# A change to a kernel

A Trainium2 kernel in Tile for eight cores. Each change is traced through the code before it is run; then its result is given, and at the end why.

## The reference

~~~python
import math
import jax, jax.numpy as jnp
from jax import lax
import numpy as np
D_MODEL = 1024
BATCH = 1
SEQ = 512
DEPTH = 1
ATTN_HEADS = 8
ATTN_HEAD_DIM = 64
ATTN_WIDTH = ATTN_HEADS * ATTN_HEAD_DIM
GMLP_GROUPS = 8
GMLP_GROUP_DIM = 64
GMLP_WIDTH = GMLP_GROUPS * GMLP_GROUP_DIM
MIX_WIDTH = ATTN_WIDTH + GMLP_WIDTH
IN_COLS = 3 * ATTN_WIDTH + 2 * GMLP_WIDTH
Q_BLOCK = 128
GMLP_CHUNK = 128
PEER_HEADS = 8
PEER_N_KEYS = 128
PEER_N_EXPERTS = PEER_N_KEYS * PEER_N_KEYS
PEER_QUERY_DIM = 256
PEER_HALF = PEER_QUERY_DIM // 2
PEER_TOPK = 16
PEER_TOKEN_BLOCK = 128
PLE_DIM = 256
LN_EPS = 1e-5
DEEPNORM_ALPHA = (2.0 * DEPTH) ** 0.25
DEEPNORM_BETA = (8.0 * DEPTH) ** -0.25
kernel_name = "hybrid_sb_attn_gmlp_peer_deepnorm"
def layer_norm(x, g, b):
    xf = x.astype(jnp.float32)
    mu = jnp.mean(xf, axis=-1, keepdims=True)
    var = jnp.mean(jnp.square(xf - mu), axis=-1, keepdims=True)
    y = (xf - mu) * lax.rsqrt(var + LN_EPS)
    return (y * g.astype(jnp.float32) + b.astype(jnp.float32)).astype(x.dtype)
def rms_norm(x, g):
    xf = x.astype(jnp.float32)
    y = xf * lax.rsqrt(jnp.mean(jnp.square(xf), axis=-1, keepdims=True) + LN_EPS)
    return (y * g.astype(jnp.float32)).astype(x.dtype)
def stick_breaking_attention(q, k, v):
    B, S, H, dh = q.shape
    nb = S // Q_BLOCK
    qh = q.transpose(0, 2, 1, 3)
    kh = k.transpose(0, 2, 1, 3)
    vh = v.transpose(0, 2, 1, 3)
    q_blocks = qh.reshape(B, H, nb, Q_BLOCK, dh).transpose(2, 0, 1, 3, 4)
    starts = jnp.arange(nb, dtype=jnp.int32) * Q_BLOCK
    scale = 1.0 / math.sqrt(dh)
    s_idx = jnp.arange(S, dtype=jnp.int32)
    def block(args):
        qb, start = args
        z = jnp.einsum('bhtd,bhsd->bhts', qb, kh).astype(jnp.float32) * scale
        t_idx = start + jnp.arange(Q_BLOCK, dtype=jnp.int32)
        mask = s_idx[None, :] < t_idx[:, None]
        log_beta = jax.nn.log_sigmoid(z)
        log_1m_beta = jnp.where(mask, jax.nn.log_sigmoid(-z), 0.0)
        suffix = lax.cumsum(log_1m_beta, axis=3, reverse=True) - log_1m_beta
        a = jnp.where(mask, jnp.exp(log_beta + suffix), 0.0)
        return jnp.einsum('bhts,bhsd->bhtd', a.astype(vh.dtype), vh)
    out = lax.map(block, (q_blocks, starts))
    return out.transpose(1, 0, 3, 2, 4).reshape(B, S, H * dh)
def gmlp_spatial_gating(u, v, vn_g, vn_b, w_s, b_s):
    B, S, _ = v.shape
    nc = S // GMLP_CHUNK
    v = layer_norm(v, vn_g, vn_b)
    vc = v.reshape(B, nc, GMLP_CHUNK, GMLP_GROUPS, GMLP_GROUP_DIM)
    causal = jnp.tril(jnp.ones((GMLP_CHUNK, GMLP_CHUNK), dtype=w_s.dtype))
    mixed = jnp.einsum('gts,bcsgd->bctgd', w_s * causal[None], vc)
    mixed = mixed + b_s.T[None, None, :, :, None]
    return u * mixed.reshape(B, S, GMLP_WIDTH)
def peer(x, w_q, sub_keys, u_tab, v_tab):
    B, S, D = x.shape
    q = (x @ w_q).reshape(B, S, PEER_HEADS, 2, PEER_HALF)
    scores = jnp.einsum('bshpk,hpnk->bshpn', q, sub_keys).astype(jnp.float32)
    s1, i1 = lax.top_k(scores[:, :, :, 0, :], PEER_TOPK)
    s2, i2 = lax.top_k(scores[:, :, :, 1, :], PEER_TOPK)
    cand = (s1[..., :, None] + s2[..., None, :]).reshape(B, S, PEER_HEADS, PEER_TOPK * PEER_TOPK)
    top_s, top_c = lax.top_k(cand, PEER_TOPK)
    ia = top_c // PEER_TOPK
    ib = top_c % PEER_TOPK
    ids = (jnp.take_along_axis(i1, ia, axis=-1) * PEER_N_KEYS
           + jnp.take_along_axis(i2, ib, axis=-1))
    gates = jax.nn.softmax(top_s, axis=-1).astype(x.dtype)
    T = B * S
    nblk = T // PEER_TOKEN_BLOCK
    xt = x.reshape(nblk, PEER_TOKEN_BLOCK, D)
    idt = ids.reshape(nblk, PEER_TOKEN_BLOCK, PEER_HEADS, PEER_TOPK)
    gt = gates.reshape(nblk, PEER_TOKEN_BLOCK, PEER_HEADS, PEER_TOPK)
    def block(args):
        xb, idb, gb = args
        ue = jnp.take(u_tab, idb, axis=0)
        h = jnp.einsum('thkd,td->thk', ue, xb)
        act = gb * jax.nn.gelu(h, approximate=False)
        ve = jnp.take(v_tab, idb, axis=0)
        return jnp.einsum('thk,thkd->td', act, ve)
    out = lax.map(block, (xt, idt, gt))
    return out.reshape(B, S, D)
def setup_float32(seed: int = 0) -> dict:
    key = jax.random.key(0)
    ks = jax.random.split(key, 24)
    f32 = jnp.float32
    n = lambda k, shape, s: jax.random.normal(k, shape, f32) * s
    L = DEPTH
    return {
        "x": n(ks[0], (BATCH, SEQ, D_MODEL), 1.0),
        "p": n(ks[1], (DEPTH, BATCH, SEQ, PLE_DIM), 1.0),
        "w_in": n(ks[2], (L, D_MODEL, IN_COLS), D_MODEL ** -0.5),
        "attn_out_g": 1.0 + n(ks[3], (L, ATTN_WIDTH), 0.05),
        "gmlp_vn_g": 1.0 + n(ks[4], (L, GMLP_WIDTH), 0.05),
        "gmlp_vn_b": n(ks[5], (L, GMLP_WIDTH), 0.02),
        "gmlp_ws": n(ks[6], (L, GMLP_GROUPS, GMLP_CHUNK, GMLP_CHUNK), GMLP_CHUNK ** -0.5),
        "gmlp_bs": 1.0 + n(ks[7], (L, GMLP_GROUPS, GMLP_CHUNK), 0.1),
        "gmlp_out_g": 1.0 + n(ks[8], (L, GMLP_WIDTH), 0.05),
        "w_out": n(ks[9], (L, MIX_WIDTH, D_MODEL), MIX_WIDTH ** -0.5 * DEEPNORM_BETA),
        "ln1_g": 1.0 + n(ks[10], (L, D_MODEL), 0.05),
        "ln1_b": n(ks[11], (L, D_MODEL), 0.02),
        "peer_wq": n(ks[12], (L, D_MODEL, PEER_HEADS * PEER_QUERY_DIM), D_MODEL ** -0.5),
        "peer_subkeys": n(ks[13], (L, PEER_HEADS, 2, PEER_N_KEYS, PEER_HALF), PEER_HALF ** -0.5),
        "peer_u": n(ks[14], (L, PEER_N_EXPERTS, D_MODEL), D_MODEL ** -0.5),
        "peer_v": n(ks[15], (L, PEER_N_EXPERTS, D_MODEL), DEEPNORM_BETA),
        "ln2_g": 1.0 + n(ks[16], (L, D_MODEL), 0.05),
        "ln2_b": n(ks[17], (L, D_MODEL), 0.02),
        "ple_wproj": n(ks[18], (L, PLE_DIM, D_MODEL), PLE_DIM ** -0.5 * DEEPNORM_BETA),
        "ple_wgate": n(ks[19], (L, D_MODEL, D_MODEL), D_MODEL ** -0.5),
        "ple_bgate": n(ks[20], (L, D_MODEL), 0.02),
        "ln3_g": 1.0 + n(ks[21], (L, D_MODEL), 0.05),
        "ln3_b": n(ks[22], (L, D_MODEL), 0.02),
    }
def reference_float32(x, p, w_in, attn_out_g, gmlp_vn_g, gmlp_vn_b, gmlp_ws, gmlp_bs, gmlp_out_g, w_out,
              ln1_g, ln1_b, peer_wq, peer_subkeys, peer_u, peer_v, ln2_g, ln2_b,
              ple_wproj, ple_wgate, ple_bgate, ln3_g, ln3_b):
    B, S, D = x.shape
    for i in range(DEPTH):
        h = x @ w_in[i]
        q, k, v, gu, gv = jnp.split(
            h, [ATTN_WIDTH, 2 * ATTN_WIDTH, 3 * ATTN_WIDTH, 3 * ATTN_WIDTH + GMLP_WIDTH], axis=-1)
        hs = (B, S, ATTN_HEADS, ATTN_HEAD_DIM)
        attn = stick_breaking_attention(q.reshape(hs), k.reshape(hs), v.reshape(hs))
        attn = rms_norm(attn, attn_out_g[i])
        gm = gmlp_spatial_gating(jax.nn.gelu(gu, approximate=False), jax.nn.gelu(gv, approximate=False),
                                 gmlp_vn_g[i], gmlp_vn_b[i], gmlp_ws[i], gmlp_bs[i])
        gm = rms_norm(gm, gmlp_out_g[i])
        mix = jnp.concatenate([attn, gm], axis=-1) @ w_out[i]
        x = layer_norm(DEEPNORM_ALPHA * x + mix, ln1_g[i], ln1_b[i])
        ffn = peer(x, peer_wq[i], peer_subkeys[i], peer_u[i], peer_v[i])
        x = layer_norm(DEEPNORM_ALPHA * x + ffn, ln2_g[i], ln2_b[i])
        gate = jax.nn.sigmoid(x @ ple_wgate[i] + ple_bgate[i])
        ple = gate * (p[i] @ ple_wproj[i])
        x = layer_norm(DEEPNORM_ALPHA * x + ple, ln3_g[i], ln3_b[i])
    return x
_drawn_inputs = setup_float32
def setup_float32(seed=0):
    import zlib
    import numpy as np
    out = dict(_drawn_inputs(seed))
    spreads = {}
    factors = {'gmlp_vn_b': 3.793, 'ln2_b': 2.969, 'ple_bgate': 29.207, 'ln3_b': 2.835}
    for name, (base, spread) in spreads.items():
        noise = np.random.default_rng([zlib.crc32(name.encode()), seed]).standard_normal(out[name].shape)
        drawn = base * np.exp(spread * noise) if base else spread * noise
        out[name] = __import__('jax').numpy.asarray(drawn.astype(out[name].dtype))
    for name, factor in factors.items():
        out[name] = (out[name] * factor).astype(out[name].dtype)
    return out
def setup_inputs():
    return {k: jnp.asarray(v).astype(jnp.bfloat16) for k, v in setup_float32(0).items()}
def reference(**inputs):
    out = reference_float32(**{k: v.astype(jnp.float32) for k, v in inputs.items()})
    return jax.tree.map(lambda v: v.astype(jnp.bfloat16), out)
~~~

## The kernel

This version passes the check below. Parts that the changes do not touch are left out, as marked.

~~~python
from concourse import mybir
import concourse.bass as bass
BF = mybir.dt.bfloat16
F32 = mybir.dt.float32
F16 = mybir.dt.float16
I32 = mybir.dt.int32
ALU = mybir.AluOpType
ACT = mybir.ActivationFunctionType
RG = [list(range(8))]
CORES = ("core_a", "core_b", "hbm")
ALPHA = 2.0 ** 0.25
EPS = 1e-5
# ... lines 13 to 31 left out
def _body(tc, nc, ins, out, pid, sb, ps):
    def T(shape, dt, name, **kw):
        return sb.tile(shape, dt, name=name, **kw)
    def P(shape, dt, name, tag, bufs):
        return ps.tile(shape, dt, name=name, tag=tag, bufs=bufs)
    def Z(shape, name, dt=F32):
        return P(shape, dt, name, "z", 4)
    def M(shape, name, dt=F32):
        return P(shape, dt, name, "m", 2)
    def TP(shape, name, dt=BF):
        return P(shape, dt, name, "tp", 2)
    dma = nc.sync.dma_start
    from concourse.masks import make_identity
    idb = T([128, 128], BF, "idb")
# ... lines 46 to 49 left out
    xf = T([128, 4, 1024], BF, "xf", tag="Fr")
    xs = ins["x"][0]
    win = T([128, 8, 8, 64], BF, "win", tag="or")
    w3 = ins["w_in"][0].rearrange("(k p) c -> p k c", p=128)
    def load_x(tt):
        dma(out=xf[:, tt, :], in_=xs[tt * 128:tt * 128 + 128, :])
    def load_win(slot, seg):
        dma(out=win[:, :, slot, :], in_=w3[:, :, bass.ds(pid * 64 + seg * 512, 64)])
# ... lines 58 to 66 left out
    wor = T([128, 8, 1024], BF, "wor", tag="wor")
# ... lines 68 to 76 left out
    vw = [T([128, 8, 1024], BF, f"vw{i}") for i in range(2)]
# ... lines 78 to 87 left out
    bsr = T([1, 128], BF, "bsr")
# ... lines 89 to 94 left out
        for dh in range(2):
            dma(out=x_nat[dh * 64:dh * 64 + 64, :], in_=xs[bass.ds(pid * 64, 64), dh * 512:dh * 512 + 512])
        dma(out=skn[:], in_=ins["peer_subkeys"][0, 0].rearrange("p n k -> n p k"))
# ... lines 98 to 102 left out
    rows = {}
    def load_rows(names):
        for nm, tag in names:
# ... lines 106 to 110 left out
        for nm, tag in names:
# ... lines 112 to 126 left out
    onesel = T([128, 1], BF, "onesel")
    nc.gpsimd.memset(onesel[:], 1.0 / 512)
    ones1 = T([1, 64], BF, "ones1")
    nc.gpsimd.memset(ones1[:], 1.0)
    epst = T([128, 1], F32, "epst")
# ... lines 132 to 140 left out
    iorep = T([128, 128, 16], F16, "iorep", tag="iorep")
    idh = T([128, 128], F16, "idh")
    nc.vector.tensor_copy(idh[:], idb[:])
    pairm = T([128, 128], F32, "pairm")
    for h in range(2):
        sl = slice(h * 64, h * 64 + 64)
        for c in range(2):
            nc.vector.tensor_scalar(out=pairm[sl, c * 64:c * 64 + 64], in0=idb[sl, sl], scalar1=1.0 / 1024, scalar2=None, op0=ALU.mult)
    pair4 = T([128, 128], F32, "pair4")
    for c in range(4):
        sl = slice(c * 32, c * 32 + 32)
# ... lines 152 to 157 stand in the diff
    mixa = T([128, 8, 64], F16, "mixa")
    x1A = [T([128, 8, 4, 64], F16, f"x1A{i}") for i in range(2)]
    keyr = T([64, 8, 48], F16, "keyr")
    with tc.collective(replica_groups=RG, shared_outs=[t[:] for t in [stall, mixg, mixa] + x1A + [keyr]], sems=6) as cc:
        sems = list(cc.sems)
        def send(dst, src, **kw):
            s = sems.pop(0)
            inc = cc.remote_dma_broadcast_einops(dst, src, remote_sem=s, **kw)
            return lambda: cc.wait_inc(s, inc, acquire=[dst])
        pw = M([128, 512], "pw")
# ... lines 168 to 182 stand in the diff
                nc.tensor.matmul(pd[:], warm[:, 0:128], warm[:], start=True, stop=True)
        psA = Z([128, 512], "psA")
        psB = Z([64, 512], "psB")
        for k in range(8):
            nc.tensor.matmul(psA[:], win[:, k, 0:2, :], xT[:, k, :], start=k == 0, stop=k == 7)
        for k in range(8):
            nc.tensor.matmul(psB[:], win[:, k, 2, :], xT[:, k, :], start=k == 0, stop=k == 7)
        gv = T([128, 4, 64], F16, "gv", tag="gv")
        nc.scalar.activation(gv[:], psV[:, :, 64:128], ACT.Gelu)
        vh = T([128, 4, 64], F16, "vh", tag="vh")
        nc.vector.tensor_copy(vh[:], psV[:, :, 0:64])
        gu = T([128, 512], F16, "gu", tag="fs2")
# ... lines 195 to 197 left out
        gsq = T([128, 4, 64], F32, "gsq", tag="e0")
        nc.vector.tensor_mul(gsq[:], gv[:], gv[:])
        nc.vector.tensor_reduce(out=gst[:, :, 0], in_=gv[:], axis=mybir.AxisListType.X, op=ALU.add)
        nc.vector.tensor_reduce(out=gst[:, :, 1], in_=gsq[:], axis=mybir.AxisListType.X, op=ALU.add)
        nc.vector.tensor_scalar(out=qT[0:64], in0=psA[0:64, :], scalar1=0.125, scalar2=None, op0=ALU.mult)
        nc.scalar.activation(gu[64:128, :], psA[64:128, :], ACT.Gelu)
        nc.scalar.preload_act_table(ACT.Softplus)
# ... lines 205 to 211 stand in the diff
        nc.tensor.transpose(pws[:], wsn[:], idb[:])
        pgo = TP([128, 8], "pgo")
        nc.tensor.transpose(pgo[:], gbo[:], idb[0:8, 0:8])
        for half in (1, 0):
            nc.vector.tensor_copy(kT[0:64, half * 256:half * 256 + 256], psB[:, half * 256:half * 256 + 256])
        zt = [None] * 4
        sp = T([128, 4, 512], F16, "sp", tag="gr2")
        for j in (3, 2, 1, 0):
            w = 512 - 128 * j
            z = Z([128, w], f"z{j}")
            nc.tensor.matmul(z[:], kT[0:64, j * 128:j * 128 + 128], qT[0:64, j * 128:], start=True, stop=False, skip_group_check=True)
            nc.tensor.matmul(z[:, 0:128], idb[:], zneg[:], start=False, stop=True, skip_group_check=True)
            zt[j] = z
            nc.scalar.activation(sp[:, j, 0:w], z[:], ACT.Softplus)
        nc.scalar.preload_act_table_set("natural_log_exp_and_others")
# ... lines 227 to 233 stand in the diff
        gmv = T([128, 4, 2], F32, "gmv")
        nc.vector.tensor_scalar(out=gmv[:], in0=gtot[:], scalar1=1.0 / 512, scalar2=None, op0=ALU.mult)
# ... lines 236 to 241 stand in the diff
        nc.vector.tensor_copy(goT[:], pgo[:])
        fold_wos(0, 8)
# ... lines 244 to 250 stand in the diff
        vlh = T([128, 4, 64], F16, "vlh", tag="vlh")
        nc.vector.tensor_add(vlh[:], vln[:], vnb[:].unsqueeze(1).to_broadcast([128, 4, 64]))
        aT = T([128, 4, 512], F16, "aT", tag="gr3")
        psO = M([64, 512], "psO")
        nc.tensor.matmul(psO[:], warm[:, 0:64], warm[:], start=True, stop=False, skip_group_check=True)
        for i in (3, 2, 1, 0):
            w = 512 - 128 * i
            for j in range(3, i - 1, -1):
                wj = 512 - 128 * j
                off = (j - i) * 128
                nc.tensor.matmul(zt[i][:, off:off + wj], (ntri if i == j else none_)[:], sp[:, j, 0:wj], start=False, stop=j == i, skip_group_check=True)
            nc.scalar.activation(aT[:, i, 0:w], zt[i][:], ACT.Exp)
        for i in (3, 2, 1, 0):
            c0 = i * 128
            nc.tensor.matmul(psO[:, c0:], vh[:, i, :], aT[:, i, 0:512 - c0], start=False, stop=i == 0, skip_group_check=True)
        mixO = T([64, 512], F16, "mixO", tag="mixO")
# ... lines 267 to 278 stand in the diff
        psk = TP([128, 2, 128], "psk")
        for pp in range(2):
            nc.tensor.transpose(psk[:, pp, :], skn[:, pp, :], idb[:])
        skT = T([128, 2, 128], BF, "skT", tag="skT")
        nc.vector.tensor_copy(skT[:], psk[:])
        pqs = []
        wqT = T([128, 2, 8, 128], BF, "wqT", tag="oa0")
        for pp in range(2):
            pq = TP([128, 8, 128], "pq")
            for k in range(8):
                nc.tensor.transpose(pq[:, k, :], wqn[:, k, pp * 128:pp * 128 + 128], idb[:])
            pqs.append(pq)
        nc.vector.tensor_copy(wqT[:, 0], pqs[0][:])
        nc.scalar.copy(wqT[:, 1], pqs[1][:])
        pgb = TP([128, 32], "pgb")
        nc.tensor.transpose(pgb[:], gb[:], idb[0:32, 0:32])
        gbT = T([128, 32], F32, "gbT")
# ... lines 296 to 301 stand in the diff
                nc.tensor.transpose(pu[:, k, :], un[a // 8][:, a % 8, k * 128:k * 128 + 128], idb[:])
            return pu
        def ft_ev(a, pu, eng):
            (nc.vector.tensor_copy if eng == 0 else nc.scalar.copy)(un[a // 8][:, a % 8, :], pu[:].rearrange("p k b -> p (k b)"))
# ... lines 306 to 373 stand in the diff
            for c in range(2):
                for dh in range(2):
                    k = dh * 4 + i * 2 + c
                    g, b = gbT[:, k:k + 1], gbT[:, 8 + k:9 + k]
                    if i == 0:
                        nc.vector.tensor_scalar(out=x1T[i][:, 2 * dh + c, :], in0=ptx[i][:, c, dh], scalar1=g, scalar2=b, op0=ALU.mult, op1=ALU.add)
                    else:
                        nc.scalar.activation(x1T[i][:, 2 * dh + c, :], ptx[i][:, c, dh], ACT.Identity, bias=b, scale=g)
            rx.append(send(x1A[i][:], x1T[i][:], repeat="R p c t -> S p R c t"))
# ... lines 383 to 399 stand in the diff
        x1n = T([128, 512], F32, "x1n", tag="yy2")
        nc.gpsimd.tensor_tensor(out=x1n[:], in0=z1[:], in1=rows["ln1_g"][:], op=ALU.mult)
        nc.gpsimd.tensor_tensor(out=x1n[:], in0=x1n[:], in1=rows["ln1_b"][:], op=ALU.add)
        for a in range(16):
            dma(out=vw[a // 8][:, a % 8, :], in_=v3[:, a, :])
        wgt = T([128, 8, 1024], BF, "wgt", tag="wor")
# ... lines 406 to 409 left out
        bgr = T([1, 1024], BF, "bgr", tag="tg")
        dma(out=bgr[:], in_=ins["ple_bgate"][:, :])
        pn = T([64, 256], BF, "pn")
        dma(out=pn[:], in_=ins["p"][0, 0])
        wpj = T([128, 2, 1024], BF, "wpj", tag="iorep")
        dma(out=wpj[:], in_=ins["ple_wproj"][0].rearrange("(k p) c -> p k c", p=128))
        gh = T([128, 16, 8, 64], F16, "gh", tag="gh")
        def hstep(a):
            ph = Z([128, 512], "ph")
            for k in KORD:
                xa, sl = xk(k)
# ... lines 421 to 423 left out
        for tt in range(4):
            for k in KORD:
                xa, sl = xk(k)
# ... lines 427 to 431 left out
        for tt in range(4):
# ... lines 433 to 457 left out
        for i0, ni, nj in groups:
            for dst, s1, s2, op in ((cand, v1[:], top[:, :, 1, :], ALU.add), (code, ia[:], ib[:], ALU.bitwise_or)):
                nc.vector.tensor_tensor(
                    out=dst[:, :, o:o + ni * nj].rearrange("p h (i j) -> p h i j", i=ni),
                    in0=s1[:, :, i0:i0 + ni].unsqueeze(3).to_broadcast([128, 4, ni, nj]),
                    in1=s2[:, :, 0:nj].unsqueeze(2).to_broadcast([128, 4, ni, nj]), op=op)
            o += ni * nj
        gexp = T([128, 4, NC_], F32, "gexp", tag="x_nat")
        nc.scalar.activation(gexp[:], cand[:], ACT.Exp)
        nc.scalar.preload_act_table(ACT.Gelu)
# ... lines 468 to 473 stand in the diff
            for p0 in (0, 2):
                for tt in (p0, p0 + 1):
                    nc.vector.max(out=dst[:, tt, 0:8], in_=src[:, tt])
                for tt in (p0, p0 + 1):
                    nc.vector.match_replace(out=tmp[:, tt], in_to_replace=dst[:, tt, 0:8], in_values=src[:, tt], imm_value=imm)
                for tt in (p0, p0 + 1):
                    nc.vector.max(out=dst[:, tt, 8:16], in_=tmp[:, tt])
# ... lines 481 to 500 left out
        for u in range(2):
            sl = slice(u * 64, u * 64 + 64)
            nc.vector.tensor_copy(keys[:, :, u, 0:2, :], abi[sl])
            nc.vector.tensor_mul(keys[:, :, u, 2, :], graw[sl], gz[sl].unsqueeze(2).to_broadcast([64, 4, 16]))
        rkey = send(keyr[:], keys[:].rearrange("p u w v k -> p (u w) (v k)"), rearrange="R q S f -> S q R f")
        rkey()
    Gr01 = T([128, 2, 8, 16, 16], F16, "Gr01", tag="gr01")
# ... lines 508 to 516 stand in the diff
            nc.tensor.transpose(pkt[:, v, :], kv[:, v].rearrange("p r k -> p (r k)"), idh[0:64, 0:64])
        kT3 = T([128, 3, 64], F16, "kT3")
        nc.vector.tensor_copy(kT3[:], pkt[:])
        hstep(7)
        hstep(8)
        rG = []
        for tt in range(4):
            oa = T([128, 128, 16], F16, "oa", tag=f"oa{tt % 2}")
# ... lines 525 to 529 left out
            nc.vector.tensor_tensor(out=oa[:], in0=oa[:], in1=bc(2), op=ALU.mult)
            gs = T([128, 8, 16, 16], F16, "gs", tag="ga", bufs=2)
            for q in range(4):
                pg = (TP if q % 2 == 0 else M)([128, 4, 128], "pg", F32)
                for t in range(4):
                    nc.tensor.matmul(pg[:, t, :], ob[:, :, q * 4 + t], oa[:, :, q * 4 + t], start=True, stop=True)
                nc.scalar.copy(gs[:].rearrange("p s a t -> p (s a) t")[:, :, q * 4:q * 4 + 4], pg[:].rearrange("p t a -> p a t"))
# ... lines 537 to 542 stand in the diff
            rG[tt]()
            at = T([128, 16, 8, 16], F16, "at", tag="ga", bufs=2)
            grv = Gr[tt].rearrange("p r a t -> p a r t")
            for hf in range(2):
                sl = slice(hf * 8, hf * 8 + 8)
                nc.vector.tensor_tensor(out=at[:, sl], in0=gh[:, sl, :, tt * 16:tt * 16 + 16], in1=grv[:, sl], op=ALU.mult)
# ... lines 549 to 565 stand in the diff
                nc.tensor.transpose(ppT[:, k, :], pn[:, k * 128:k * 128 + 128], idb[0:64, 0:64])
            pT = T([128, 2, 64], BF, "pT")
            nc.vector.tensor_copy(pT[:], ppT[:])
            return pT
        def wproj2(pT):
            pps = M([128, 2, 256], "pps")
            for h in range(2):
                for k in range(2):
                    for c in range(4):
                        nc.tensor.matmul(pps[c * 32:c * 32 + 32, h, :], pT[:, k, h * 32:h * 32 + 32], wpj[:, k, c * 256:c * 256 + 256], start=k == 0, stop=k == 1, tile_position=(0, c * 32))
            pph = T([128, 2, 256], F16, "pph", tag="sq")
            nc.scalar.mul(pph[:], pps[:], 0.5)
# ... lines 578 to 651 stand in the diff
        nc.scalar.preload_act_table_set("natural_log_exp_and_others")
        for tt in range(4):
# ... lines 654 to 681 stand in the diff
    s = sems.pop(0)
    inc = cc.remote_dma_broadcast_einops(dst, src, remote_sem=s, **kw)
    return lambda: cc.wait_inc(s, inc, acquire=[dst])
~~~

## The check

Each version is built for the chip and then run in the instruction-level simulator with its race detector on. The run must end, and the outputs must be finite and agree with the reference within bounds. A version can fail by a data race, a semaphore race, a deadlock, NaN or inf, wrong values, a read of memory that it has not written, or a refusal by the build. The simulator fills memory that was never written with NaN and refuses most reads of bytes that still belong to an earlier tile. Tile gives a tile its slot at its first write; tiles of one tag take their slots in the order in which the code first writes them, while other ready work may be reordered; a deadlock over slots is found when the kernel is built. The race detector takes semaphore waits and drains, with what follows from them, as order. Queue order serves between TensorE's matmuls and transposes, except in the row-tile case below; on another engine it does not order a compute instruction's write after an earlier compute instruction's read, whatever the distance. It also counts as data races, when nothing orders them, two engines on one PSUM bank and 32-partition quadrant, reads included; two matmuls from different row tiles of one tiling mode into one bank and quadrant; and two Pool instructions in which different Q7 cores both read or both write the same 16 partitions, the cores being counted from each operand's start partition. A wait on an engine's compute instruction covers its earlier compute instructions. Most reads of SBUF or PSUM bytes last written under another tensor's name are refused, padding included.

## Change 1, to the kernel above

~~~diff
--- before.py
+++ after.py
@@ -152,6 +152,10 @@
         nc.vector.tensor_scalar(out=pair4[sl, :].rearrange("p (c t) -> p c t", c=4), in0=idb[sl, sl].unsqueeze(1).to_broadcast([32, 4, 32]), scalar1=1.0 / 1024, scalar2=None, op0=ALU.mult)
     perm = T([128, 128], F16, "perm")
     nc.vector.tensor_copy(perm[:].rearrange("p (c u q) -> p u c q", c=4, u=2), idb[:].rearrange("p (u c q) -> p u c q", u=2, c=4))
+    sel2 = T([128, 2, 2], BF, "sel2")
+    nc.vector.memset(sel2[:], 0.0)
+    for v in range(2):
+        nc.vector.memset(sel2[:, v, v:v + 1], 1.0)
     selm = T([128, 2, 2, 128], F16, "selm")
     stall = T([128, 8, 8], F32, "stall")
     mixg = T([128, 8, 64], F16, "mixg")
@@ -168,15 +172,16 @@
         for i in range(6):
             nc.tensor.matmul(pw[:], warm[:, 0:128], warm[:], start=True, stop=True)
         xT = T([128, 8, 512], BF, "xT", tag="gr01")
-        for tt in range(4):
-            px = Z([128, 8, 128], f"px{tt}", BF)
-            for k in range(8):
-                nc.tensor.transpose(px[:, k], xf[:, tt, k * 128:k * 128 + 128], idb[:])
-            (nc.scalar.copy if tt == 1 else nc.vector.tensor_copy)(xT[:, :, tt * 128:tt * 128 + 128], px[:])
         psV = M([128, 4, 128], "psV")
-        for tt in range(4):
-            for k in range(8):
-                nc.tensor.matmul(psV[:, tt, :], xT[:, k, tt * 128:tt * 128 + 128], win[:, k, 3:5, :], start=k == 0, stop=k == 7)
+        for t0 in (0, 2):
+            for tt in (t0, t0 + 1):
+                px = Z([128, 8, 128], f"px{tt}", BF)
+                for k in range(8):
+                    nc.tensor.transpose(px[:, k], xf[:, tt, k * 128:k * 128 + 128], idb[:])
+                (nc.scalar.copy if tt == 2 else nc.vector.tensor_copy)(xT[:, :, tt * 128:tt * 128 + 128], px[:])
+            for tt in (t0, t0 + 1):
+                for k in range(8):
+                    nc.tensor.matmul(psV[:, tt, :], xT[:, k, tt * 128:tt * 128 + 128], win[:, k, 3:5, :], start=k == 0, stop=k == 7)
         def dummy(n):
             pd = TP([128, 512], "pd", F32)
             for _ in range(n):
@@ -205,7 +210,6 @@
         rstall = send(stall[:], gst[:].rearrange("p a b -> p (a b)"), repeat="R p f -> S p R f")
         for i, nm in enumerate(("ln1_g", "ln1_b", "ln2_g", "ln2_b")):
             gdma(out=gb[i * 8:i * 8 + 8, :], in_=ins[nm][0].rearrange("(k p) -> k p", p=128))
-        nc.gpsimd.iota(iorep[:], [[1, 128], [0, 16]], base=0, channel_multiplier=0, allow_small_or_imprecise_dtypes=True)
         dma(out=junkf[:], in_=gst[0:8, 0:2, 0:2].rearrange("p a b -> p (a b)"))
         load_small()
         pws = TP([128, 128], "pws")
@@ -227,7 +231,7 @@
         wos = T([128, 8, 1024], F16, "wos", tag="gh")
         def fold_wos(lo, hi):
             for s in range(lo, hi):
-                nc.vector.tensor_scalar(out=wos[:, s, :], in0=wor[:, s, :], scalar1=goT[:, s:s + 1], scalar2=None, op0=ALU.mult)
+                (nc.gpsimd if s < 3 else nc.vector).tensor_scalar(out=wos[:, s, :], in0=wor[:, s, :], scalar1=goT[:, s:s + 1], scalar2=None, op0=ALU.mult)
         rstall()
         gtot = T([128, 4, 2], F32, "gtot")
         nc.vector.tensor_reduce(out=gtot[:].rearrange("p a b -> p (a b)"), in_=stall[:].rearrange("p r f -> p f r"), axis=mybir.AxisListType.X, op=ALU.add)
@@ -236,6 +240,9 @@
         gvar = T([128, 4], F32, "gvar")
         nc.vector.tensor_mul(gvar[:], gmv[:, :, 0], gmv[:, :, 0])
         nc.vector.tensor_sub(gvar[:], gmv[:, :, 1], gvar[:])
+        bsr2 = T([1, 2, 128], BF, "bsr2")
+        for i in range(2):
+            nc.vector.tensor_copy(bsr2[:, i, :], bsr[:])
         wT = T([128, 128], BF, "wT")
         nc.vector.tensor_mul(wT[:], pws[:], wmask[:])
         goT = T([128, 8], F32, "goT")
@@ -244,7 +251,7 @@
         grs = T([128, 4], F32, "grs")
         nc.scalar.activation(grs[:], gvar[:], ACT.Ln, bias=epst[:])
         nc.scalar.activation(grs[:], grs[:], ACT.Exp, scale=-0.5)
-        vln = T([128, 4, 64], F16, "vln", tag="e0v")
+        vln = T([128, 4, 64], F16, "vln", tag="e0")
         for c in range(4):
             nc.vector.tensor_scalar(out=vln[:, c, :], in0=gv[:, c, :], scalar1=gmv[:, c, 0:1], scalar2=grs[:, c:c + 1], op0=ALU.subtract, op1=ALU.mult)
         nc.vector.tensor_mul(vln[:], vln[:], vng[:].unsqueeze(1).to_broadcast([128, 4, 64]))
@@ -267,12 +274,14 @@
         nc.vector.tensor_copy(mixO[:, 0:256], psO[:, 0:256])
         nc.scalar.copy(mixO[:, 256:512], psO[:, 256:512])
         rma = send(mixa[0:64], mixO[:], rearrange="R p (S t) -> S p R t")
-        psG = Z([128, 512], "psG")
-        for c in range(4):
-            nc.tensor.matmul(psG[64:128, c * 128:c * 128 + 128], vlh[:, c, :], wT[:], start=True, stop=False, skip_group_check=True)
-            nc.tensor.matmul(psG[64:128, c * 128:c * 128 + 128], ones1[:], bsr[:], start=False, stop=True, skip_group_check=True)
         mixT = T([128, 512], F16, "mixT", tag="fs3")
-        nc.vector.tensor_mul(mixT[64:128, :], gu[64:128, :], psG[64:128, :])
+        psG = [Z([128, 256], f"psG{i}") for i in range(2)]
+        for i in range(2):
+            nc.tensor.matmul(psG[i][64:128, :], ones1[:], bsr2[:].rearrange("p a b -> p (a b)"), start=True, stop=False, skip_group_check=True)
+            for c in (2 * i, 2 * i + 1):
+                nc.tensor.matmul(psG[i][64:128, (c % 2) * 128:(c % 2) * 128 + 128], vlh[:, c, :], wT[:], start=False, stop=c % 2 == 1, skip_group_check=True)
+        for i in range(2):
+            nc.vector.tensor_mul(mixT[64:128, i * 256:i * 256 + 256], gu[64:128, i * 256:i * 256 + 256], psG[i][64:128, :])
         rmg = send(mixg[64:128], mixT[64:128, :], rearrange="R p (S t) -> S p R t")
         dma(out=junk[:], in_=mixT[64:72, 0:8])
         load_u(4, 12)
@@ -296,6 +305,30 @@
         nc.vector.tensor_copy(gbT[:], pgb[:])
         ax = T([128, 512], F32, "ax", tag="tg")
         nc.vector.tensor_scalar(out=ax[:], in0=x_nat[:], scalar1=ALPHA, scalar2=None, op0=ALU.mult)
+        rma()
+        rmg()
+        mix = (mixa, mixg)
+        msq = T([128, 8, 64], BF, "msq", tag="e1")
+        psP = [M([128, 512], f"psP{g}") for g in range(2)]
+        for g in range(2):
+            sl = slice(g * 64, g * 64 + 64)
+            nc.vector.tensor_mul(msq[sl], mix[g][sl], mix[g][sl])
+        rms = T([128, 2], F32, "rms")
+        for g in range(2):
+            sl = slice(g * 64, g * 64 + 64)
+            for s in range(8):
+                for dh in range(2):
+                    nc.tensor.matmul(psP[g][dh * 64:dh * 64 + 64, :], mix[g][sl, s, :], wos[sl, s, dh * 512:dh * 512 + 512], start=s == 0, stop=s == 7)
+            psS = TP([128, 1], f"psS{g}", F32)
+            for s in range(8):
+                for dh in range(2):
+                    nc.tensor.matmul(psS[dh * 64:dh * 64 + 64, :], msq[sl, s, :], onesel[sl], start=s == 0, stop=s == 7)
+            nc.scalar.activation(rms[:, g:g + 1], psS[:], ACT.Ln, bias=epst[:])
+            nc.scalar.activation(rms[:, g:g + 1], rms[:, g:g + 1], ACT.Exp, scale=-0.5)
+        y1 = T([128, 512], F32, "y1", tag="yy")
+        st1 = T([128, 2], F32, "st1")
+        nc.vector.scalar_tensor_tensor(out=ax[:], in0=psP[0][:], scalar=rms[:, 0:1], in1=ax[:], op0=ALU.mult, op1=ALU.add)
+        nc.vector.scalar_tensor_tensor(out=y1[:], in0=psP[1][:], scalar=rms[:, 1:2], in1=ax[:], op0=ALU.mult, op1=ALU.add, accum_out=st1[:, 0:1])
         def ft_mm(a):
             pu = Z([128, 8, 128], f"pu{a}", BF)
             for k in range(8):
@@ -306,68 +339,37 @@
         def ft(a, eng):
             ft_ev(a, ft_mm(a), eng)
         wp = T([128, 8, 256], F16, "wp", tag="ga", bufs=2)
+        pwps = []
         for k2 in range(4):
-            pwp = M([128, 2, 256], "pwp")
+            pwp = Z([128, 2, 256], "pwp")
             for kk in range(2):
                 for pp in range(2):
                     nc.tensor.matmul(pwp[:, kk, pp * 128:pp * 128 + 128], wqT[:, pp, k2 * 2 + kk, :], skT[:, pp, :], start=True, stop=True)
-            (nc.vector.tensor_copy if k2 % 2 == 0 else nc.scalar.copy)(wp[:, k2 * 2:k2 * 2 + 2, :], pwp[:])
-        ft(0, 0)
-        ft(1, 1)
-        ft(2, 0)
-        ft(3, 1)
-        rma()
-        rmg()
-        mix = (mixa, mixg)
-        msq = T([128, 8, 64], BF, "msq", tag="e1")
-        psP = [M([128, 512], f"psP{g}") for g in range(2)]
-        for g in range(2):
-            sl = slice(g * 64, g * 64 + 64)
-            nc.vector.tensor_mul(msq[sl], mix[g][sl], mix[g][sl])
-        for s in range(8):
-            for dh in range(2):
-                for g in range(2):
-                    sl = slice(g * 64, g * 64 + 64)
-                    nc.tensor.matmul(psP[g][dh * 64:dh * 64 + 64, :], mix[g][sl, s, :], wos[sl, s, dh * 512:dh * 512 + 512], start=s == 0, stop=s == 7)
-            if s == 2:
-                psS = [TP([128, 1], f"psS{g}", F32) for g in range(2)]
-                for s2 in range(8):
-                    for dh in range(2):
-                        for g in range(2):
-                            sl = slice(g * 64, g * 64 + 64)
-                            nc.tensor.matmul(psS[g][dh * 64:dh * 64 + 64, :], msq[sl, s2, :], onesel[sl], start=s2 == 0, stop=s2 == 7)
-        rms = T([128, 2], F32, "rms")
-        for g in range(2):
-            nc.scalar.activation(rms[:, g:g + 1], psS[g][:], ACT.Ln, bias=epst[:])
-        nc.scalar.activation(rms[:], rms[:], ACT.Exp, scale=-0.5)
-        y1 = T([128, 512], F32, "y1", tag="yy")
-        st1 = T([128, 2], F32, "st1")
-        nc.vector.scalar_tensor_tensor(out=ax[:], in0=psP[0][:], scalar=rms[:, 0:1], in1=ax[:], op0=ALU.mult, op1=ALU.add)
-        nc.vector.scalar_tensor_tensor(out=y1[:], in0=psP[1][:], scalar=rms[:, 1:2], in1=ax[:], op0=ALU.mult, op1=ALU.add, accum_out=st1[:, 0:1])
-        def layer_norm_stats(y, st, nm):
-            sq = T([128, 512], BF, "sq", tag="sq")
-            nc.scalar.activation(sq[:], y[:], ACT.Square, accum_out=st[:, 1:2])
-            if nm == "1":
-                pus.append(ft_mm(4))
-                pus.append(ft_mm(5))
-            pst = TP([128, 2], "pst" + nm, F32)
-            nc.tensor.matmul(pst[:], pairm[:], st[:], start=True, stop=True)
-            mv = T([128, 2], F32, "mv" + nm)
-            nc.vector.tensor_copy(mv[:], pst[:])
-            nvar = T([128, 1], F32, "nvar" + nm)
-            nc.vector.scalar_tensor_tensor(out=nvar[:], in0=mv[:, 0:1], scalar=mv[:, 0:1], in1=mv[:, 1:2], op0=ALU.mult, op1=ALU.subtract)
-            rs = T([128, 1], F32, "rs" + nm)
-            nc.scalar.activation(rs[:], nvar[:], ACT.Ln, bias=epst[:], scale=-1.0)
-            nc.scalar.activation(rs[:], rs[:], ACT.Exp, scale=-0.5)
-            return mv, rs
-        pus = []
-        mv1, rs1 = layer_norm_stats(y1, st1, "1")
+            pwps.append(pwp)
+        def wp_ev(k2, eng):
+            (nc.vector.tensor_copy if eng == 0 else nc.scalar.copy)(wp[:, k2 * 2:k2 * 2 + 2, :], pwps[k2][:])
+        sq = T([128, 512], BF, "sq", tag="sq")
+        nc.scalar.activation(sq[:], y1[:], ACT.Square, accum_out=st1[:, 1:2])
+        wp_ev(0, 0)
+        wp_ev(1, 1)
+        pst = TP([128, 2], "pst1", F32)
+        nc.tensor.matmul(pst[:], pairm[:], st1[:], start=True, stop=True)
+        mv1 = T([128, 2], F32, "mv1")
+        nvar1 = T([128, 1], F32, "nvar1")
+        nc.vector.tensor_copy(mv1[:], pst[:])
+        nc.vector.scalar_tensor_tensor(out=nvar1[:], in0=mv1[:, 0:1], scalar=mv1[:, 0:1], in1=mv1[:, 1:2], op0=ALU.mult, op1=ALU.subtract)
+        rs1 = T([128, 1], F32, "rs1")
+        nc.scalar.activation(rs1[:], nvar1[:], ACT.Ln, bias=epst[:], scale=-1.0)
+        nc.scalar.activation(rs1[:], rs1[:], ACT.Exp, scale=-0.5)
+        wp_ev(2, 0)
+        pus = [ft_mm(0)]
         z1 = T([128, 512], F16, "z1", tag="zz")
         nc.vector.tensor_scalar(out=z1[:], in0=y1[:], scalar1=mv1[:, 0:1], scalar2=rs1[:], op0=ALU.subtract, op1=ALU.mult)
         ptx = [TP([128, 2, 2, 64], f"ptx{i}", F16) for i in range(2)]
         for c in range(4):
             nc.tensor.transpose(ptx[c // 2][:, c % 2], z1[:, c * 128:c * 128 + 128], idh[:])
-        pus.append(ft_mm(6))
+        pus.append(ft_mm(1))
+        pus.append(ft_mm(2))
         x1T = [T([128, 4, 64], F16, f"x1T{i}", tag=f"xxT{i}") for i in range(2)]
         rx = []
         for i in range(2):
@@ -383,17 +385,15 @@
         def xk(k):
             return x1A[(k // 2) % 2], 2 * (k // 4) + k % 2
         KORD = (0, 1, 4, 5, 2, 3, 6, 7)
-        nc.gpsimd.memset(selm[:], 0.0)
-        for h in range(2):
-            for c2 in range(2):
-                nc.vector.tensor_copy(selm[:, h, c2, :].rearrange("p (d c t) -> p d c t", d=2, c=2)[:, :, c2, :], idb[:].rearrange("p (d h t) -> p d h t", d=2, h=2)[:, :, h, :])
-        for a in range(4, 7):
-            ft_ev(a, pus[a - 4], a % 2)
-        for a in range(7, 12):
+        wp_ev(3, 1)
+        for a in range(0, 3):
+            ft_ev(a, pus[a], a % 2)
+        for a in range(3, 9):
             ft(a, a % 2)
         nc.scalar.preload_act_table(ACT.Gelu)
         rx[0]()
         rx[1]()
+        nc.gpsimd.iota(iorep[:], [[1, 128], [0, 16]], base=0, channel_multiplier=0, allow_small_or_imprecise_dtypes=True)
         dma(out=junk[0:1], in_=x1A[1][0:1, 0, 0, 0:8])
         load_u(12, 16)
         load_rows((("ln1_g", "rg"), ("ln1_b", "rb")))
@@ -468,6 +468,8 @@
         for a in range(3, 7):
             hstep(a)
             ft(9 + a, 1)
+            if a < 6:
+                ft(13 + a - 3, 1)
         th = T([128, 4, 16], F32, "th")
         def top16(dst, src, imm):
             tmp = T([128, 4, NC_], F32, "c2", tag="fs2")
@@ -508,9 +510,9 @@
     Gr = [Gr01[:, 0], Gr01[:, 1]] + [T([128, 8, 16, 16], F16, f"Gr{i}", tag=f"gr{i}")[:] for i in (2, 3)]
     Frt = T([128, 2, 8, 256], F16, "Frt", tag="Fr")
     Ort = T([128, 2, 8, 256], BF, "Ort", tag="or")
-    with tc.collective(replica_groups=RG, shared_outs=[Gr01[:], Gr[2], Gr[3], Frt[:], Ort[:]], sems=10) as cc:
+    with tc.collective(replica_groups=RG, shared_outs=[Gr01[:], Gr[2], Gr[3], Frt[:], Ort[:]], sems=13) as cc:
         sems = list(cc.sems)
-        kv = T([64, 3, 8, 16], F16, "kv")
+        kv = T([64, 3, 8, 16], F16, "kv", tag="kv")
         nc.vector.tensor_copy(kv[:], keyr[:].rearrange("p r (v k) -> p v r k", v=3))
         pkt = TP([128, 3, 64], "pkt", F16)
         for v in range(3):
@@ -537,6 +539,10 @@
             rG.append(send2(cc, sems, Gr[tt], gs[:], rearrange="R p S a t -> S p R a t"))
             for a in ((9, 10), (11, 12), (13, 14), (15,))[tt]:
                 hstep(a)
+        nc.gpsimd.memset(selm[:], 0.0)
+        for h in range(2):
+            for c2 in range(2):
+                nc.vector.tensor_copy(selm[:, h, c2, :].rearrange("p (d c t) -> p d c t", d=2, c=2)[:, :, c2, :], idb[:].rearrange("p (d h t) -> p d h t", d=2, h=2)[:, :, h, :])
         x1h = T([128, 512], F16, "x1h", tag="zz")
         nc.scalar.mul(x1h[:], x1n[:], ALPHA)
         def make_at(tt):
@@ -549,17 +555,45 @@
             return at
         rF = []
         def v_step(tt, at, hooks):
-            pf = [Z([128, 512], f"pf{dh}") for dh in range(2)]
-            for a in range(16):
-                for dh in range(2):
-                    nc.tensor.matmul(pf[dh][:], at[:, a].rearrange("p r t -> p (r t)"), vw[a // 8][:, a % 8, dh * 512:dh * 512 + 512], start=a == 0, stop=a == 15)
-                if a in hooks:
-                    hooks[a]()
+            last = tt == 3
+            pf0 = Z([128, 512], "pf0")
+            if last:
+                pf1 = [Z([128, 256], f"pf1{i}") for i in range(2)]
+            else:
+                pf1 = [Z([128, 512], "pf1")]
+            n1 = len(pf1)
+            w1 = 512 // n1
             fs = T([128, 2, 512], F16, "fs", tag=f"fs{tt % 2}")
-            for dh in range(2):
-                (nc.vector.tensor_copy if dh == 0 else nc.scalar.copy)(fs[:, dh], pf[dh][:])
+            def mm0(a):
+                nc.tensor.matmul(pf0[:], at[:, a].rearrange("p r t -> p (r t)"), vw[a // 8][:, a % 8, 0:512], start=a == 0, stop=a == 15)
+            def mm1(a):
+                for i in range(n1):
+                    nc.tensor.matmul(pf1[i][:], at[:, a].rearrange("p r t -> p (r t)"), vw[a // 8][:, a % 8, 512 + i * w1:512 + i * w1 + w1], start=a == 0, stop=a == 15)
             u = tt % 2
-            rF.append(send2(cc, sems, Frt[u * 64:u * 64 + 64, tt // 2], fs[:].rearrange("p d f -> p (d f)"), rearrange="R (S q) (c f) -> S (c q) R f", sizes={"c": 4}))
+            dst = Frt[u * 64:u * 64 + 64, tt // 2]
+            if last:
+                for a in range(16):
+                    mm0(a)
+                    if a % 2 == 0 and a // 2 in hooks:
+                        hooks[a // 2]()
+                nc.scalar.copy(fs[:, 0], pf0[:])
+                rF.append(send2(cc, sems, dst[0:32], fs[:, 0], rearrange="R (S q) (c f) -> S (c q) R f", sizes={"c": 2}))
+                for a in range(16):
+                    mm1(a)
+                    if a % 2 == 0 and 8 + a // 2 in hooks:
+                        hooks[8 + a // 2]()
+                nc.vector.tensor_copy(fs[:, 1, 0:256], pf1[0][:])
+                nc.scalar.copy(fs[:, 1, 256:512], pf1[1][:])
+                rF.append(send2(cc, sems, dst[32:64], fs[:, 1], rearrange="R (S q) (c f) -> S (c q) R f", sizes={"c": 2}))
+            else:
+                for a in range(16):
+                    mm0(a)
+                    mm1(a)
+                    if a in hooks:
+                        hooks[a]()
+                nc.vector.tensor_copy(fs[:, 0], pf0[:])
+                nc.scalar.copy(fs[:, 1], pf1[0][:])
+                rF.append(send2(cc, sems, dst, fs[:].rearrange("p d f -> p (d f)"), rearrange="R (S q) (c f) -> S (c q) R f", sizes={"c": 4}))
         def wproj1():
             ppT = TP([128, 2, 64], "ppT")
             for k in range(2):
@@ -578,74 +612,111 @@
             return pph
         class Tail:
             pass
-        def t_stats(o, y, nm):
+        def t_stats(o, y, nm, on_act):
             sq = T([128, 256], BF, "sqt", tag="skn")
-            nc.scalar.activation(sq[:], y, ACT.Square, accum_out=o.st[:, 1:2])
-            def fin():
+            if on_act:
+                nc.scalar.activation(sq[:], y, ACT.Square, accum_out=o.st[:, 1:2])
+            else:
+                nc.vector.scalar_tensor_tensor(out=sq[:], in0=y, scalar=1.0, in1=y, op0=ALU.mult, op1=ALU.mult, accum_out=o.st[:, 1:2])
+            def fin(want_std):
                 o.pst = TP([128, 2], "pstt", F32)
                 nc.tensor.matmul(o.pst[:], pair4[:], o.st[:], start=True, stop=True)
                 o.mv = T([128, 2], F32, f"mvt{nm}")
                 nc.vector.tensor_copy(o.mv[:], o.pst[:])
                 nv = T([128, 1], F32, f"nvt{nm}")
                 nc.vector.scalar_tensor_tensor(out=nv[:], in0=o.mv[:, 0:1], scalar=o.mv[:, 0:1], in1=o.mv[:, 1:2], op0=ALU.mult, op1=ALU.subtract)
-                o.rs = T([128, 1], F32, f"rst{nm}")
-                nc.scalar.activation(o.rs[:], nv[:], ACT.Ln, bias=epst[:], scale=-1.0)
-                nc.scalar.activation(o.rs[:], o.rs[:], ACT.Exp, scale=-0.5)
+                o.rs = T([128, 2], F32, f"rst{nm}")
+                nc.scalar.activation(nv[:], nv[:], ACT.Ln, bias=epst[:], scale=-1.0)
+                if want_std:
+                    o.ms = T([128, 2], F16, f"mst{nm}")
+                    nc.vector.tensor_scalar(out=o.ms[:, 0:1], in0=o.mv[:, 0:1], scalar1=-1.0, scalar2=None, op0=ALU.mult)
+                    nc.scalar.activation(o.ms[:, 1:2], nv[:], ACT.Exp, scale=0.5)
+                nc.scalar.activation(o.rs[:, 0:1], nv[:], ACT.Exp, scale=-0.5)
             return fin
         def t1(h):
             o = Tail()
             rF[2 * h]()
             rF[2 * h + 1]()
+            if h == 1:
+                rF[4]()
             pr = M([128, 256], "pr")
             for c2 in range(2):
                 nc.tensor.matmul(pr[:], selm[:, h, c2, :], x1h[:, c2 * 256:c2 * 256 + 256], start=c2 == 0, stop=False)
             for r in range(8):
                 nc.tensor.matmul(pr[:], perm[:], Frt[:, h, r, :], start=False, stop=r == 7)
             o.st = T([128, 2], F32, f"stt{h}")
-            o.y = T([128, 256], F32, f"y2{h}", tag=("fs2", "fs3")[h])
+            o.y = T([128, 256], F16, f"y2{h}", tag=("mixO", "kv")[h])
             nc.vector.tensor_scalar(out=o.y[:], in0=pr[:], scalar1=1.0, scalar2=0.0, op0=ALU.mult, op1=ALU.add, accum_out=o.st[:, 0:1])
-            o.fin = t_stats(o, o.y[:], f"{h}a")
+            o.fin = t_stats(o, o.y[:], f"{h}a", True)
             return o
-        def t1b(h, o):
-            o.fin()
-            nc.scalar.preload_act_table(ACT.Tanh)
-            o.z = T([128, 256], F16, f"z2{h}", tag=("gv", "vh")[h])
-            nc.vector.tensor_scalar(out=o.z[:], in0=o.y[:], scalar1=o.mv[:, 0:1], scalar2=o.rs[:], op0=ALU.subtract, op1=ALU.mult)
         def t2(h, o):
             pt = TP([128, 2, 4, 32], "ptt", F16)
             for cc_ in range(2):
-                nc.tensor.transpose(pt[:, cc_].rearrange("p c t -> p (c t)"), o.z[:, cc_ * 128:cc_ * 128 + 128], idh[:])
-            tmp = T([128, 2, 4, 32], F32, f"tmpt{h}", tag="mixO")
-            g4 = gbT[:, 16:24].rearrange("p (d c) -> p c d", c=2).unsqueeze(3).to_broadcast([128, 2, 4, 32])
-            b4 = gbT[:, 24:32].rearrange("p (d c) -> p c d", c=2).unsqueeze(3).to_broadcast([128, 2, 4, 32])
-            nc.vector.tensor_tensor(out=tmp[:], in0=pt[:], in1=g4, op=ALU.mult)
-            o.xT = T([128, 8, 32], F16, f"x2T{h}", tag=f"xxT{h}")
-            nc.vector.tensor_tensor(out=o.xT[:].rearrange("p (d c) t -> p c d t", c=2), in0=tmp[:], in1=b4, op=ALU.add)
+                nc.tensor.transpose(pt[:, cc_].rearrange("p c t -> p (c t)"), o.y[:, cc_ * 128:cc_ * 128 + 128], idh[:])
+            o.xT = T([128, 2, 4, 32], F16, f"x2T{h}", tag=f"xxT{h}")
+            nc.vector.tensor_copy(o.xT[:], pt[:])
+        def t2b(h, o):
+            o.pgt = M([128, 256], "pgt")
+            for k in range(8):
+                for c in range(4):
+                    nc.tensor.matmul(o.pgt[c * 32:c * 32 + 32, :], o.xT[:, k % 2, k // 2, :], wgf[:, k, c * 256:c * 256 + 256], start=k == 0, stop=False, tile_position=(0, c * 32), skip_group_check=True)
+        def t1b(h, o):
+            o.fin(True)
+            nc.scalar.mul(o.rs[:, 1:2], o.rs[:, 0:1], 0.5)
+            nc.scalar.preload_act_table(ACT.Tanh)
+        def t3(h, o, pph):
+            pm = TP([2, 128], "pm", F16)
+            nc.tensor.transpose(pm[:], o.ms[:], idh[:])
+            mr = T([2, 128], F16, f"mr{h}")
+            nc.vector.tensor_copy(mr[:], pm[:])
+            for c in range(4):
+                nc.tensor.matmul(o.pgt[c * 32:c * 32 + 32, :], mr[:, c * 32:c * 32 + 32], csb[:, c * 256:c * 256 + 256], start=False, stop=True, tile_position=(0, c * 32), skip_group_check=True)
+            o.z = T([128, 256], F16, f"z2{h}", tag=("gv", "vh")[h])
+            nc.vector.tensor_scalar(out=o.z[:], in0=o.y[:], scalar1=o.mv[:, 0:1], scalar2=o.rs[:, 0:1], op0=ALU.subtract, op1=ALU.mult)
             o.xn = T([128, 256], F32, f"x2n{h}", tag=("e0", "e1")[h])
             nc.vector.tensor_mul(o.xn[:], o.z[:], rows["ln2_g"][:])
             nc.vector.tensor_add(o.xn[:], o.xn[:], rows["ln2_b"][:])
-        def t3(h, o, pph):
-            pgt = M([128, 256], "pgt")
-            for c in range(4):
-                nc.tensor.matmul(pgt[c * 32:c * 32 + 32, :], ones1[:, 0:32], bgr[:, c * 256:c * 256 + 256], start=True, stop=False, tile_position=(0, c * 32), skip_group_check=True)
-            for k in range(8):
-                for c in range(4):
-                    nc.tensor.matmul(pgt[c * 32:c * 32 + 32, :], o.xT[:, k, :], wgt[:, k, c * 256:c * 256 + 256], start=False, stop=k == 7, tile_position=(0, c * 32), skip_group_check=True)
             tg = T([128, 256], F32, f"tgt{h}", tag="x_nat")
-            nc.scalar.activation(tg[:], pgt[:], ACT.Tanh, scale=0.5)
+            nc.scalar.activation(tg[:], o.pgt[:], ACT.Tanh, scale=o.rs[:, 1:2])
             nc.scalar.preload_act_table_set("natural_log_exp_and_others")
             nc.vector.scalar_tensor_tensor(out=tg[:], in0=tg[:], scalar=1.0, in1=pph[:, h, :], op0=ALU.add, op1=ALU.mult)
-            nc.vector.scalar_tensor_tensor(out=o.y[:], in0=o.xn[:], scalar=ALPHA, in1=tg[:], op0=ALU.mult, op1=ALU.add, accum_out=o.st[:, 0:1])
-            o.fin = t_stats(o, o.y[:], f"{h}b")
+            o.y3 = T([128, 256], F32, f"y3{h}", tag=("fs2", "fs3")[h])
+            nc.vector.scalar_tensor_tensor(out=o.y3[:], in0=o.xn[:], scalar=ALPHA, in1=tg[:], op0=ALU.mult, op1=ALU.add, accum_out=o.st[:, 0:1])
+            o.fin = t_stats(o, o.y3[:], f"{h}b", False)
         def t4(h, o):
-            o.fin()
-            nc.vector.scalar_tensor_tensor(out=o.y[:], in0=o.y[:], scalar=o.mv[:, 0:1], in1=rows["ln3_g"][:], op0=ALU.subtract, op1=ALU.mult)
+            o.fin(False)
+            nc.vector.scalar_tensor_tensor(out=o.y3[:], in0=o.y3[:], scalar=o.mv[:, 0:1], in1=rows["ln3_g"][:], op0=ALU.subtract, op1=ALU.mult)
             ob_ = T([128, 256], BF, f"obt{h}", tag=("vlh", "skT")[h])
-            nc.vector.scalar_tensor_tensor(out=ob_[:], in0=o.y[:], scalar=o.rs[:], in1=rows["ln3_b"][:], op0=ALU.mult, op1=ALU.add)
-            send2(cc, sems, Ort[:, h], ob_[:], repeat="R p f -> S p R f")()
+            nc.vector.scalar_tensor_tensor(out=ob_[:], in0=o.y3[:], scalar=o.rs[:, 0:1], in1=rows["ln3_b"][:], op0=ALU.mult, op1=ALU.add)
             ov = out[0].rearrange("(r h t) (c f) -> h c t r f", r=8, h=2, c=4)
-            for c in range(4):
-                dma(out=ov[h, c], in_=Ort[c * 32:c * 32 + 32, h])
+            n = 2
+            rO = [send2(cc, sems, Ort[i * 64:i * 64 + 64, h], ob_[i * 64:i * 64 + 64], repeat="R p f -> S p R f") for i in range(n)]
+            for i in range(n):
+                rO[i]()
+                for c in (2 * i, 2 * i + 1):
+                    dma(out=ov[h, c], in_=Ort[c * 32:c * 32 + 32, h])
+        wgf = wgt[:].rearrange("p k c -> p (k c)").bitcast(F16).rearrange("p (k c) -> p k c", k=8)
+        accs = {}
+        def gate_acc(k):
+            for v, off in ((0, 16), (1, 24)):
+                if k == 0:
+                    accs[v] = T([128, 1024], F32, f"acc{v}", tag=f"oa{v}")
+                    nc.vector.tensor_scalar(out=accs[v][:], in0=wgt[:, 0, :], scalar1=gbT[:, off:off + 1], scalar2=None, op0=ALU.mult)
+                else:
+                    nc.vector.scalar_tensor_tensor(out=accs[v][:], in0=wgt[:, k, :], scalar=gbT[:, off + k:off + k + 1], in1=accs[v][:], op0=ALU.mult, op1=ALU.add)
+            nc.vector.tensor_scalar(out=wgf[:, k, :], in0=wgt[:, k, :], scalar1=gbT[:, 16 + k:17 + k], scalar2=None, op0=ALU.mult)
+        csb = T([2, 1024], F16, "csb", tag="ob0c")
+        acch = T([128, 2, 1024], F16, "acch", tag="ob0")
+        def gate_rows():
+            for v in range(2):
+                nc.vector.tensor_copy(acch[:, v, :], accs[v][:])
+        def gate_rows2():
+            for dh in range(2):
+                pc = TP([2, 512], "pc", F32)
+                for v in range(2):
+                    nc.tensor.matmul(pc[:], sel2[:, v, :], acch[:, v, dh * 512:dh * 512 + 512], start=v == 0, stop=False)
+                nc.tensor.matmul(pc[:], sel2[0:1, 1, :], bgr[:, dh * 512:dh * 512 + 512], start=False, stop=True)
+                nc.scalar.copy(csb[:, dh * 512:dh * 512 + 512], pc[:])
         at = make_at(0)
         nxt = {}
         box = {}
@@ -654,28 +725,36 @@
             if tt < 3:
                 nxt[tt + 1] = make_at(tt + 1)
             hooks = {}
+            if tt == 0:
+                for k in range(5):
+                    gate_acc(k)
             if tt == 1:
+                for k in range(5, 8):
+                    gate_acc(k)
+                gate_rows()
                 hooks[2] = lambda: box.__setitem__("p", wproj1())
                 hooks[8] = lambda: box.__setitem__("p", wproj2(box["p"]))
+                hooks[14] = gate_rows2
             if tt == 2:
                 hooks[4] = lambda: box.__setitem__("t", t1(0))
-                hooks[9] = lambda: t1b(0, box["t"])
-                hooks[14] = lambda: t2(0, box["t"])
+                hooks[7] = lambda: t2(0, box["t"])
+                hooks[8] = lambda: t1b(0, box["t"])
+                hooks[10] = lambda: t2b(0, box["t"])
+                hooks[13] = lambda: t3(0, box["t"], box["p"])
             if tt == 3:
-                hooks[2] = lambda: t3(0, box["t"], box["p"])
-                hooks[8] = lambda: t4(0, box["t"])
+                hooks[2] = lambda: t4(0, box["t"])
             v_step(tt, at if tt == 0 else nxt[tt], hooks)
         def keep_warm(n):
             pd = Z([128, 512], "pd2")
             for _ in range(n):
                 nc.tensor.matmul(pd[:], idb[:], vw[0][:, 0, 0:512], start=True, stop=True)
-        keep_warm(7)
+        keep_warm(6)
         o = t1(1)
-        keep_warm(5)
+        keep_warm(1)
+        t2(1, o)
+        keep_warm(2)
         t1b(1, o)
-        keep_warm(6)
-        t2(1, o)
-        keep_warm(4)
+        t2b(1, o)
         t3(1, o, box["p"])
         t4(1, o)
 def send2(cc, sems, dst, src, **kw):
~~~

### Trace

1. Hunks in order.
- `sel2` [128,2,2] BF is added.
- `xT`/`psV` are interleaved in pairs of tt (tags z, m).
- `iota` of `iorep` moves to after `rx[1]()`.
- `fold_wos` sends s<3 to gpsimd.
- `bsr2` [1,2,128] is added, and `vln` moves to tag e0.
- `psG` splits into two z tiles.
- The mixing matmuls (`psP`, `psS`) move ahead of `wp`; `pwp` moves from m to z, evacuated by `wp_ev`.
- Layer-norm 1 is inlined, and the `ft` calls are redistributed.
- `selm` moves late.
- A second `ft` is added in the `hstep(3..6)` loop.
- The second collective gets `sems=13`, and `kv` gets a tag.
- `v_step` splits its last trip; the tail folds ln2 into the gate weights (`wgf`, `csb`, `acch`); the output is sent in halves.

2. `sel2`: the zero memset and then `sel2[:, v, v:v + 1] = 1.0` give sel2[:,0]=[1,0] and sel2[:,1]=[0,1]. It is complete before `gate_rows2` reads it.

3. `xT`/`psV`: px0 and px1 are transposed, then psV[:,0] and psV[:,1], then px2 and px3. Four z tiles meet four slots. psV is 4×128 fp32, one bank. Does `start` at tt=2 harm tt=0? It clears bits and not data (the Trainium skill, PSUM page), and the tt=0 group is already finished. Harmless.

4. `psG`: for i=0, `ones1` × `bsr2` (K=1, N=256) starts the bank over partitions 64-127. Then c=0 writes columns 0-127 and c=1 writes 128-255, both with start=False. The bits are set by the bias matmul, so both add. i=1 covers c=2,3 in its own bank. `bsr2` is filled from `bsr` for both i. This is the same sum as before.

5. `vln` on tag e0 is first written after `gsq`, whose reader is the earlier `tensor_reduce` into `gst`. Tile makes the slot wait for that reader. `fold_wos` on gpsimd has SBUF operands only (`wor`, `goT`, `wos`), and each instruction starts at partition 0 for every operand, so core k keeps its own partitions.

6. PSUM slots around layer norm 1. Tag tp goes psk, pq, pq, pgb, psS0, psS1, pst1, ptx0, ptx1, each freed by a reader written before the second-next tile. In tag z, four `pwp` fill four slots. `wp_ev(0)`, `wp_ev(1)`, `wp_ev(2)` precede or accompany `ft_mm(0)`, `ft_mm(1)`, `ft_mm(2)`, which take three freed slots. `wp_ev(3, 1)` frees the fourth before `ft(3)`. No cycle. Row groups g=0 and g=1 write different tiles `psP[0]`/`psP[1]` and `psS0`/`psS1`, so no two row tiles share a bank.

7. Coverage of `ft`. `ft_mm(a)` transposes the eight 128×128 blocks of `un[a // 8][:, a % 8, ...]`, and `ft_ev` writes the result back over the same bytes. `hstep(a)` needs each a transposed, so each a must be visited an odd number of times.
- Before: `ft(0..3)`, evacuations 4,5,6, `ft(7..11)`, then `ft(9 + a, 1)` for a=3..6, that is 12,13,14,15. Each of 0..15 appears once.
- After: evacuations 0,1,2 and `for a in range(3, 9)`, that is 3..8. Printed so far: 0..8.

8. The later loop, by hand: `ft(9 + a, 1)` is unchanged and `if a < 6: ft(13 + a - 3, 1)` is new.
- a=3: ft(12), ft(13).
- a=4: ft(13), ft(14).
- a=5: ft(14), ft(15).
- a=6: ft(15).

So 12 is visited once, and 13, 14 and 15 twice. Blocks 9, 10 and 11 are never visited.

9. Could omitted lines cover 9, 10 and 11? Those lines are common to both versions. In the earlier version 7..11 were already transposed once, so an unseen single `ft` of 9..11 would have undone them there. The printed count was exactly complete, so the gap is real.

10. What do the double visits give? The first pass turns block B into B^T in place, and the second gives B back. `un` for 13, 14, 15 ends as loaded, as do 9, 10, 11. The bytes are finite and written, the shapes are square (128×128), and Tile orders the in-place accesses by dependencies. Nothing is refused here. `hstep(9)` to `hstep(15)`, called in the second collective, contract over the wrong axis for six of sixteen blocks, so `gh` holds wrong h values for six sixteenths of this core's experts. They go through Gelu into `at` and then `v_step`. The expert values have scale DEEPNORM_BETA, so the ffn term changes visibly before ln2.

11. `iorep`: the iota is written before the `wpj` DMA on the same tag, and `wpj` waits for the readers of `iorep`, so the order of first writes stands. `selm` is written before t1(0) reads it.

12. Semaphores in the second collective: rG 4; rF 1+1+1+2=5; output 2×2=4. The total is 13, equal to `sems=13`. t1(0) uses rF[0], rF[1] when two entries exist; t1(1) uses 2, 3, 4. `dst[0:32]` gets c=0,1 and `dst[32:64]` c=2,3, as the former (c q) layout.

13. z slots in the last `v_step`: pf0 and two pf1 tiles, three of four, with tt=2's two freed by their copies. m slots: pr0, pgt0, pr1, pgt1 alternate, and pgt0 is read by Tanh in t3(0), before t1(1).

14. Folded gate: rs·(Σ y·gW − mu·acc0 + std·(acc1 + bias)), with `ms` = (−mu, std) and rs·std = 1. `x2T[:, k % 2, k // 2]` matches pt[cc_, c] with k = 2c + cc_, and `gbT[:, 16+k]` belongs to the same k. `wgf` is written elementwise over bytes just read by the same vector instruction and both accumulators. `csb` is filled by two copies before t3(0). These agree with the reference.

15. Weighing. Slots, semaphores, banks and the new gate algebra all close. Step 8 is certain on every schedule: blocks 9 to 11 are untransposed and 13 to 15 transposed back. Nothing earlier stops the run, so the forecast is finite outputs beyond the bound.

Verdict before the run: it gives wrong values (chance of passing: 3 in 100).

### Result

The version gave wrong values.

~~~text
AssertionError: relative error 1.772695e-01 > 2e-2
assert 0.1772695081413555 < 0.02
~~~

## Trying a fix

Step 8 found the fault. Blocks 9, 10 and 11 of `un` are never transposed, and 13, 14 and 15 twice, so `hstep(9)` to `hstep(15)` use six wrong blocks, enough for the relative error 0.177 against 0.02. The two calls in the `hstep` loop must cover 9 to 15 once each.

~~~diff
--- before.py
+++ after.py
@@ -468,5 +468,5 @@
         for a in range(3, 7):
             hstep(a)
-            ft(9 + a, 1)
+            ft(6 + a, 1)
             if a < 6:
                 ft(13 + a - 3, 1)
~~~

With a from 3 to 6 the first call visits 9, 10, 11, 12 and the second 13, 14, 15; with 0 to 8 before it, every block is transposed once. `hstep(9)` and later come in the second collective, after all of them. The number of z tiles and their order stay as they ran. The remaining risk is a smaller numerical error, hidden so far, in the folded gate or the split last `v_step`; both agreed on paper. Chance of passing: 92 in 100.

The patched version passed the check.

The run passed with one changed line, `ft(6 + a, 1)`, which confirms the count of 9 to 15 and shows that no unseen calls transpose any of those blocks an odd number of times. The patch cures the fault, adds no order and gives up no part of the change. The folded gate and the split last `v_step` passed as part of the whole, but neither was tested alone; the patched version was not run on a chip.

## Why change 1 failed

The deciding rule is that an in-place transpose undoes itself: `ft(a, eng)` writes each 128x128 block back over its own bytes, so each a needs an odd number of visits before `hstep(a)` reads it. It comes from the code of `ft_mm` and `ft_ev`. Before the change, loop ranges that met without gap or overlap kept it. A chip would be harmed too: the index arithmetic is the same there and no ordering is involved (not run on a chip).

The trace in hindsight. Step 8 decided it, by running the loop by hand against the count of step 7; step 10 gave the effect. The 13 semaphores of step 12 recount as 4 + 5 + 4. Step 9 reasoned about left-out lines, and steps 7 and 10 took from them what `hstep` needs, its matmul being unprinted. The patched version leaves those lines alone and passed, which bears these steps out. It also settles, for the check, the doubts closed in steps 2 to 6 and 11 to 14, since it keeps all of those edits.

To carry over. When in-place transposes of numbered blocks are redistributed over several loops, list every block index each loop visits and check that each block is transposed an odd number of times, normally once, before its use.
